# A change to a kernel

A Trainium2 kernel in raw Bass. Each change is traced through the code before it is run; then its result is given, and at the end why.

## The inputs

From the reference program:

~~~python
D_MODEL = 1024
BATCH = 1
SEQ = 128
DEPTH = 2
DEC_BATCH = 1
DEC_SEQ = 256
PAST_LEN = 128
GRID_W = 64
POOL_WIDTH = D_MODEL // 4
POOL_WINDOWS = (2, 4, 8, 16)
POOL_GROUPS = len(POOL_WINDOWS)
POOL_GC = POOL_WIDTH // POOL_GROUPS
ATTN_HEADS = 4
HEAD_DIM = 64
V_DIM = 2 * HEAD_DIM
ATTN_WIDTH = ATTN_HEADS * V_DIM
QK_WIDTH = ATTN_HEADS * 2 * HEAD_DIM
CONV_WIDTH = D_MODEL - POOL_WIDTH - ATTN_WIDTH
CONV_K = 31
MIX_WIDTH = POOL_WIDTH + ATTN_WIDTH + CONV_WIDTH
IN_WIDTH = POOL_WIDTH + 2 * QK_WIDTH + ATTN_WIDTH + 2 * CONV_WIDTH
AXIS_DIM = HEAD_DIM // 2
ROPE_THETA = 10000.0
N_GROUPS = 4
EXPERTS_PER_GROUP = 8
N_EXPERTS = N_GROUPS * EXPERTS_PER_GROUP
TOP_K = 2
EXPERT_FF = D_MODEL // 4
ALPHA = (2 * DEPTH) ** 0.25
BETA = (8 * DEPTH) ** -0.25
LN_EPS = 1e-5
Q_BLOCK = 128
kernel_name = "hybrid_pool_diffattn_conformer_hmoe_step"
~~~

The reference program's inputs, by name, type and shape:

~~~text
x_prompt: float32 [1, 128, 1024]
x_sample: float32 [1, 256, 1024]
cache_k: float32 [1, 2, 128, 4, 2, 64]
cache_v: float32 [1, 2, 128, 4, 128]
c: float32 [1, 1024]
c_ctx: float32 [1024]
w_mod: float32 [2, 1024, 6144]
b_mod: float32 [2, 6144]
w_in: float32 [2, 1024, 2304]
w_out: float32 [2, 1024, 1024]
pool_w: float32 [2, 4, 64, 64]
pool_scale: float32 [2, 256]
diff_lambda: float32 [2, 4, 64]
subln_g: float32 [2, 128]
conv_dw: float32 [2, 31, 256]
conv_ln_g: float32 [2, 256]
conv_ln_b: float32 [2, 256]
conv_pw: float32 [2, 256, 256]
ln1_g: float32 [2, 1024]
ln1_b: float32 [2, 1024]
ln2_g: float32 [2, 1024]
ln2_b: float32 [2, 1024]
router_grp: float32 [2, 1024, 4]
router_grp_b: float32 [2, 4]
router_exp: float32 [2, 1024, 32]
router_exp_b: float32 [2, 32]
w_gate: float32 [2, 32, 1024, 256]
w_up: float32 [2, 32, 1024, 256]
w_down: float32 [2, 32, 256, 1024]
~~~

## The kernel

This version passes the check below. Parts that the changes do not touch are left out, as marked.

~~~python
from contextlib import ExitStack
import math
import numpy as np
import concourse.bass as bass
from concourse import mybir
F32 = mybir.dt.float32
I32 = mybir.dt.int32
ALU = mybir.AluOpType
ACT = mybir.ActivationFunctionType
AX = mybir.AxisListType.X
ds = bass.ds
P = 128
D = 1024
DEPTH = 2
SEQ = 128
LAT = 256
PAST = 128
T = SEQ + LAT
NT = T // P
KD = D // P
GRID_W = 64
POOL = D // 4
HEADS = 4
HD = 64
VD = 2 * HD
QK = HEADS * 2 * HD
AW = HEADS * VD
CONV = D - POOL - AW
TAPS = 31
AXIS = HD // 2
NG = 4
EPG = 8
NE = NG * EPG
# ... lines 34 to 36 left out
PAIRS = 2 * T
ST = PAIRS // P
W = 96
PADDED = PAIRS + W
RING = 4
SLOT_COLS = 768
HALF = SLOT_COLS // 2
SLOT = KD * SLOT_COLS
NMOD = 6 * KD
# ... lines 46 to 52 stand in the diff
PP = 8
POOL_COLS = 2 * PP + SEQ + 2 * PP + LAT
# ... lines 55 to 69 left out
def shape_constants():
# ... lines 71 to 100 left out
    iota = np.concatenate([np.tile(np.arange(PAIRS), (P, 1)), c["tri"]], axis=1).astype(np.float32)
# ... lines 102 to 105 left out
    def __init__(self, sem, per_layer, step=1, credit=0):
        self.sem, self.per_layer, self.step, self.credit = sem, per_layer, step, credit
    def at(self, l, n):
        return (l * self.per_layer + n) * self.step + self.credit
class Steps:
    def __init__(self, signal):
        self.raised, self.n = signal, 0
    def add(self, ins):
        self.n += 1
        ins.then_inc(self.raised.sem, 1)
        return self.n
# ... lines 117 to 123 stand in the diff
            return ctx.enter_context(nc.sbuf_tensor(name, shape, dt))
        def signal(name, per_layer, step=1, credit=0):
            return Signal(ctx.enter_context(nc.semaphore(name)), per_layer, step, credit)
        ring = sb("ring", [P, RING, SLOT])
        tail = sb("tail", [P, KD * 256])
        xT = sb("xT", [P, KD, T])
        uT = sb("uT", [P, KD, T])
        XS = max(KD * PADDED, NT * (D + PAIRS) + 2 * PAIRS)
        arena = sb("arena", [P, 2 * XS])
        PTw = sb("PTw", [P, ST, T])
        cst = sb("cst", [P, sum(n for _, n in CONST_COLS)])
        pool_blk = sb("pool_blk", [P, 2, P])
        conv_pw = sb("conv_pw", [P, 2, CONV])
# ... lines 137 to 148 left out
        subg = sb("subg", [P, 1])
        epsc = sb("epsc", [P, 1])
        chunk_tab = sb("chunk_tab", [1, 2, MAX_ROUNDS * RING], I32)
# ... lines 152 to 154 left out
        C, at = {}, 0
# ... lines 156 to 158 left out
        ident = C["ident"]
# ... lines 160 to 165 left out
        (mixT, qT, kT, ckT), end = place(0, KD * T, HEADS * T, HEADS * T, HEADS * PAST)
        assert end <= XS
        (vrow, cv, ck_rows, apad, glu, cacc, probs, dw_rows), end = place(
            XS, NT * AW, AW, QK, 2 * POOL_COLS, 2 * GLU_COLS, 2 * CONV_N, 4 * T, CONV)
        assert end <= 2 * XS
        mixT = mixT.rearrange("p (m t) -> p m t", m=KD)
# ... lines 172 to 175 left out
        apad = apad.rearrange("p (c n) -> p c n", c=2)
# ... lines 177 to 182 stand in the diff
        aT = uflat[:, 0:2 * T].rearrange("p (b k q) -> p b k q", b=2, k=NT)
        orow = uflat[:, 2 * T:2 * T + NT * AW].rearrange("p (t h e) -> p t h e", t=NT, h=HEADS)
# ... lines 185 to 193 left out
        Pm = arena[:, XS + NT * D:XS + NT * D + NT * PAIRS].rearrange("p (t n) -> p t n", t=NT)
        Pw = arena[:, XS + NT * (D + PAIRS):XS + NT * (D + PAIRS) + 2 * PAIRS].rearrange("p (t n) -> p t n", t=2)
        assert XS + NT * (D + PAIRS) + 2 * PAIRS <= 2 * XS
        sg = tail[:, 0:4 * W].rearrange("p (b f n) -> p b f n", b=2, f=2)
        assert 8 * W <= PAIRS
# ... lines 199 to 207 stand in the diff
            v = arena[:, at[0]:at[0] + n]
# ... lines 209 to 222 stand in the diff
        bstat = sb("bstat", [P, NT, 6])
        cstat = sb("cstat", [P, NT, 4])
        rms = sb("rms", [P, 2, NT * HEADS])
        ps = ctx.enter_context(nc.psum_tensor("ps", [P, 8, 512], F32))
# ... lines 227 to 238 left out
        vec_copied = signal("vec_copied", 1)
# ... lines 240 to 245 left out
        iota_loaded = signal("iota_loaded", 1, 16)
        layer_x = signal("x_ready", KD)
        slot_done = [signal(f"slot_done{s}", USES[s], credit=1) for s in range(RING)]
        slot_loaded = [signal(f"slot_loaded{s}", USES[s], 32) for s in range(RING)]
# ... lines 250 to 255 left out
        mod_added = signal("mod_bias_added", MOD_STEPS)
# ... lines 257 to 271 left out
        prob_turned = signal("prob_turned", 12)
        prob_copied = signal("prob_copied", 12)
        o_ready = signal("o_ready", 12)
        o_copied = signal("o_copied", 12)
        pads_zero = signal("pads_zero", 1)
        logits_T = signal("logits_columns", 1)
        logits_copied = signal("logits_columns_copied", 1)
# ... lines 279 to 285 stand in the diff
        crow_ready = signal("conv_rows_turned", NT)
# ... lines 287 to 290 left out
        csil_ready = signal("conv_silu", 2)
        cpw_ready = signal("conv_pointwise", 2)
        mix_ready = signal("mix_tiles", KD)
# ... lines 294 to 296 left out
        z_ready = signal("z_ready", 2 * KD)
# ... lines 298 to 308 stand in the diff
        gdiff = signal("group_diff", 1)
        gexp = signal("group_exp", 1)
        ediff = signal("expert_diff", 1)
        eexp = signal("expert_exp", 1)
        assign_ready = signal("assignment", 1)
        ranks_ready = signal("ranks", 1)
        chunk_cols = signal("chunk_columns", 1)
        chunk_turned = signal("chunk_turned", 1)
        chunks_ready = signal("chunk_list", 1)
        P_ready = signal("gather_matrix", NT)
        Pw_ready = signal("weighted_matrix", NT)
        Pw_turned = signal("weighted_turned", 2 * NT)
        PT_ready = signal("unsort_matrix", 2 * NT)
# ... lines 322 to 340 left out
        def engine_wait(eng):
            def wait(sig, l, n, alone=False):
                eng.wait_ge(sig.sem, sig.at(l, n))
                if alone:
                    eng.nop(nofuse=True)
            return wait
        w_mod, w_in, w_out = g["w_mod"], g["w_in"], g["w_out"]
        q0, k0, v0, c0 = POOL, POOL + QK, POOL + 2 * QK, POOL + 2 * QK + AW
        slot = [ring[:, s, :].rearrange("p (k n) -> p k n", k=KD) for s in range(RING)]
        gate_w = [ring[:, s, 0:KD * FF].rearrange("p (k f) -> p k f", k=KD) for s in range(RING)]
# ... lines 351 to 358 stand in the diff
            return modT[:, i, v:v + 1]
        def vcol(name, i=0):
            return vec[:, VCOL[name] + i:VCOL[name] + i + 1]
        block = ctx.enter_context(nc.Block())
        @block.sync
        def _(sp):
# ... lines 365 to 369 left out
            with sp.Fori(0, DEPTH) as l:
                before = sp.value_load(before_tab[0:1, ds(l, 1)], min_val=0, max_val=DEPTH * MAX_ROUNDS)
                def load_slot(s, use, parts):
                    sp.wait_ge(slot_done[s].sem, before + l * USES[s] + (use + 1))
                    sp.nop(nofuse=True)
                    for dst, src in parts:
                        sp.dma_start(dst, src).then_inc(slot_loaded[s].sem, 16)
                def cols(w, a, b, k0_, k1_):
                    return w[ds(l, 1), k0_ * P:k1_ * P, a:b].rearrange("o (k p) n -> p (o k) n", p=P)
                h2 = KD // 2
                def load_mod(j):
# ... lines 381 to 387 stand in the diff
                load_slot(0, 1, [(slot[0][:, :, POOL:SLOT_COLS], cols(w_in, c0, c0 + 2 * CONV, 0, KD)),
                                 (slot[0][:, :, 0:POOL], cols(w_in, 0, POOL, 0, KD))])
# ... lines 390 to 396 left out
                sp.dma_start(tail_w, cols(w_out, SLOT_COLS, D, 0, KD)).then_inc(tail_loaded.sem, 16)
# ... lines 398 to 434 left out
                pool.dma_start(conv_pw[:], g["conv_pw"][ds(l, 1)].rearrange("o (k p) n -> p (o k) n", p=P)).then_inc(mix_loaded.sem, 16)
# ... lines 436 to 459 left out
        def _(pe):
# ... lines 461 to 475 left out
            with pe.Fori(0, DEPTH) as l:
                before = pe.value_load(before_tab[0:1, ds(l, 1)], min_val=0, max_val=DEPTH * MAX_ROUNDS)
                wait(layer_x, l, KD)
                def vectors():
                    wait(vec_loaded, l, len(VECS) + 2)
                    tr(ps[:, 6, 0:NVEC], vec_rows[:], ident[0:NVEC, 0:NVEC]).then_inc(vec_ready.sem, 1)
# ... lines 482 to 487 left out
                    mm(ps[:, 4, 0:1], C["ones"][0:1, :], lam_s[0:1, 3:4], start=True, stop=True).then_inc(lam_bc.sem, 1)
# ... lines 489 to 496 stand in the diff
                            s = (sa, sb_)[g_ // 2]
                            last = mm(ps[32 * g_:32 * (g_ + 1), bank, 0:HALF], both,
                                      slot[s][:, k, (g_ % 2) * HALF:(g_ % 2 + 1) * HALF],
                                      start=(k == 0), stop=(k == KD - 1), tile_position=(0, 32 * g_))
                            if k == KD - 1:
                                last.then_inc((slot_done[s] if g_ % 2 else mod_rows).sem, 1)
                def mod_turn(j, bank):
                    wait(mod_rows_copied, l, j + 1)
                    for i in range(GROUP_TILES):
                        last = tr(ps[:, bank, i * P:(i + 1) * P], mrow[:, j % 2, i * P:(i + 1) * P], ident)
                    last.then_inc(mod_turned.sem, 1)
# ... lines 508 to 541 left out
                pe.wait_ge(slot_loaded[1].sem, l * (32 * USES[1]) + 64)
                for n in range(8):
                    if n == 6:
                        pe.wait_ge(slot_loaded[2].sem, l * (32 * USES[2]) + 64)
# ... lines 546 to 548 left out
                for t in range(NT):
# ... lines 550 to 555 stand in the diff
                last.then_inc(ck_turned.sem, 1)
                wait(proj_act, l, 14)
                for h in range(HEADS):
                    last = tr(ps[:, 3, h * P:(h + 1) * P], kT[:, h, 0:SEQ], ident)
# ... lines 560 to 565 stand in the diff
                                  cacc[:, c, a:a + P], ident)
# ... lines 567 to 615 left out
                for u in range(NU + 3):
# ... lines 617 to 624 left out
                    if 2 <= u and u - 2 < NU:
# ... lines 626 to 648 stand in the diff
                for h in range(HEADS):
# ... lines 650 to 655 stand in the diff
                    if n == KD - 1:
# ... lines 657 to 671 stand in the diff
                    if m >= 1:
                        layer_norm(0, m - 1)
# ... lines 674 to 680 stand in the diff
                for t in range(NT):
                    last = tr(ps[:, 5, t * (NG + NE):(t + 1) * (NG + NE)], lgT[:, t * P:(t + 1) * P],
                              ident[0:NG + NE, 0:NG + NE])
                last.then_inc(logits_ready.sem, 1)
                for n in range(6):
# ... lines 686 to 688 left out
                    for m in range(4):
                        last = tr(ps[:, n % 4, m * P:(m + 1) * P], uT[:, 4 * h + m, t * P:(t + 1) * P], ident)
# ... lines 691 to 712 stand in the diff
                    for t in range(NT):
# ... lines 714 to 727 stand in the diff
                wait(chunks_ready, l, 1)
                rounds = pe.value_load(rounds_tab[0:1, ds(l, 1)], min_val=1, max_val=MAX_ROUNDS)
                with pe.Fori(0, rounds) as r:
                    done = (before + r) * RING
                    def gate_up(i):
                        off = pe.value_load(chunk_tab[0:1, 1, ds(r * RING + i, 1)], min_val=0, max_val=PAIRS)
                        pe.wait_ge(exp_loaded[i].sem, (before + r) * 48 + 48)
# ... lines 735 to 787 left out
        def _(act):
            wait = engine_wait(act)
            fn = nc.scalar.activation
            ID = ACT.Identity
            act.wait_ge(s_cin.sem, 32)
            fn(krow[0:8, 2 * P:4 * P], krow[0:8, 0:2 * P], ACT.Silu).then_inc(s_crow.sem, 1)
            for m in range(KD):
                act.wait_ge(s_xt.sem, m + 1)
                fn(xT[:, m, :], ps[:, m, 0:T], ID).then_inc(layer_x.sem, 1)
            act.wait_ge(s_cT.sem, 1)
            fn(sT[:, 0:2 * KD].rearrange("p (k v) -> p v k", v=2), ps[:, 0, 0:16].rearrange("p (v k) -> p v k", v=2), ID).then_inc(s_sT.sem, 1)
            act.wait_ge(s_ctl.sem, 4)
            with act.Fori(0, DEPTH) as l:
                before = act.value_load(before_tab[0:1, ds(l, 1)], min_val=0, max_val=DEPTH * MAX_ROUNDS)
                def modulate(m, shift, scale, sig):
                    for a, b, v in SEGS:
                        last = fn(uT[:, m, a:b], xT[:, m, a:b], ID, bias=mod(shift + m, v), scale=mod(scale + m, v))
# ... lines 805 to 812 stand in the diff
                wait(layer_x, l, KD)
                mod_rows_out(0, 0)
                mod_rows_out(1, 1)
                wait(lam_dot, l, 1)
                fn(lam_s[:, 0:2], lam_s[:, 0:2], ACT.Exp).then_inc(lam_exp.sem, 1)
# ... lines 818 to 830 left out
                for n in (0, 2):
# ... lines 832 to 834 left out
                    fn(glu[:, c, GLU_LAT:GLU_LAT + LAT], ps[:, n % 4, SEQ:T], ACT.Sigmoid).then_inc(proj_act.sem, 1)
                for n in (4, 5):
                    proj_wait(n)
                    fn(apad[:, n - 4, PP:PP + SEQ], ps[:, n % 4, 0:SEQ], ID)
                    fn(apad[:, n - 4, POOL_LAT:POOL_LAT + LAT], ps[:, n % 4, SEQ:T], ID).then_inc(proj_act.sem, 1)
                for n in range(8):
                    proj_wait(6 + n)
                    fn((qT if n < HEADS else kT)[:, n % HEADS, :], ps[:, (6 + n) % 4, 0:T], ID,
                       scale=HD ** -0.5 if n < HEADS else 1.0).then_inc(proj_act.sem, 1)
                wait(kv_free, l, 0)
# ... lines 845 to 850 stand in the diff
                fn(krow[:], ps[:, 3, :], ID).then_inc(ck_copied.sem, 1)
                wait(cln_var, l, 1)
                fn(cstat[:, :, 2], cstat[:, :, 1], ACT.Sqrt, bias=epsc[:]).then_inc(cln_sd.sem, 1)
                NU = HEADS * NT
                for u in range(NU + 3):
                    if 2 <= u and u - 2 < NU:
                        w_ = u - 2
                        n = P * (1 if w_ % NT == 0 else NT)
                        wait(prob_turned, l, w_ + 1)
                        if w_ >= 2:
                            wait(o_ready, l, w_ - 1)
                        fn(aT[:, w_ % 2].rearrange("p k q -> p (k q)")[:, 0:n], ps[:, 4 + w_ % 2, 0:n], ID).then_inc(prob_copied.sem, 1)
                    if u < NU:
                        n = SEQ if u % NT == 0 else LAT + PAST
                        wait(neg_max, l, u + 1)
                        if u >= 2:
                            wait(prob_turned, l, u - 1)
                        for m in range(2):
                            last = fn(probs[:, u % 2, m, 0:n], ps[:, 2 * (u % 2) + m, 0:n], ACT.Exp,
                                      bias=small[:, u % 2, m, 1:2], accum_out=small[:, u % 2, m, 2:3])
                        last.then_inc(scores_used.sem, 1)
# ... lines 872 to 898 stand in the diff
                    last.then_inc(gated.sem, 1)
# ... lines 900 to 909 stand in the diff
                        act.wait_ge(slot_done[3].sem, before + l * USES[3] + (2 + 1))
                    elif m == 7:
                        wait(tail_used, l, 1)
                    else:
# ... lines 914 to 926 stand in the diff
                fn(gtmp, gtmp, ACT.Exp).then_inc(gexp.sem, 1)
                wait(out_k, l, 2)
                for n in range(6):
                    t, h = n // 2, n % 2
# ... lines 931 to 947 stand in the diff
                    done = (before + r) * RING
                    def take(i):
# ... lines 950 to 952 left out
                        fn(YsT[:, 0:4, ds(off, W)], ps[:, 2 + 2 * (i % 2), 0:4 * W].rearrange("p (m n) -> p m n", m=4),
                           ID).then_inc(down_act.sem, 1)
# ... lines 955 to 975 left out
        def _(dve):
# ... lines 977 to 984 left out
            with dve.Fori(0, DEPTH) as l:
                before = dve.value_load(before_tab[0:1, ds(l, 1)], min_val=0, max_val=DEPTH * MAX_ROUNDS)
                own = Steps(dve_self)
                def after(n, alone=False):
                    wait(dve_self, l, n, alone)
# ... lines 990 to 1009 left out
                def mod_add(j, bank):
                    wait(mod_turned, l, j + 1)
                    src = ps[:, bank, 0:HALF].rearrange("p (i g r) -> p g i r", i=GROUP_TILES, g=4)[:, :, :, 0:2]
                    b0 = VCOL["b_mod"] + STEP_TILES * j
                    v.tensor_tensor(modT[:, STEP_TILES * j:STEP_TILES * (j + 1), :].rearrange("p (g i) v -> p g i v", g=4), src,
                                    vec[:, b0:b0 + STEP_TILES].rearrange("p (g i) -> p g i", g=4).unsqueeze(3)
                                    .to_broadcast([P, 4, GROUP_TILES, 2]), ALU.add).then_inc(mod_added.sem, 1)
# ... lines 1017 to 1072 left out
                for n in range(8):
# ... lines 1074 to 1080 left out
                    own.add(v.tensor_tensor(rope_t[:, b + 1, :], ps[:, 4 + n % 2, 0:LAT], C["sin"], ALU.mult))
                    after(own.n)
# ... lines 1083 to 1088 stand in the diff
                    own.add(v.bn_stats(bstat[:, t, :], src))
                after(own.n, alone=True)
# ... lines 1091 to 1105 left out
                NU = HEADS * NT
                for u in range(NU + 1):
                    if u < NU:
                        n = SEQ if u % NT == 0 else LAT + PAST
                        b = u % 2
                        wait(scores_ready, l, u + 1)
                        v.tensor_reduce(small[:, b, :, 1], ps[:, 2 * b:2 * b + 2, 0:n], AX, ALU.max,
# ... lines 1113 to 1120 stand in the diff
                        wait(scores_used, l, u)
                        own.add(v.reciprocal(small[:, b, :, 3], small[:, b, :, 2]))
# ... lines 1123 to 1126 left out
                        v.scalar_tensor_tensor(probs[:, b, 0, 0:n], probs[:, b, 1, 0:n], small[:, b, 1, 0:1],
                                               probs[:, b, 0, 0:n], ALU.mult, ALU.add).then_inc(prob_ready.sem, 1)
# ... lines 1129 to 1144 stand in the diff
                        wait(gated, l, o + m + 1)
                        v.scalar_tensor_tensor(uT[:, m, :], xT[:, m, :], ALPHA, uT[:, m, :], ALU.mult, ALU.add).then_inc(z_ready.sem, 1)
                    wait(mean_ready, l, which + 1)
                    wait(z_ready, l, o + KD)
                    for m in range(KD):
                        v.scalar_tensor_tensor(uT[:, m, :], ps[:, 4, 0:T], -1.0 / D, uT[:, m, :], ALU.mult, ALU.add).then_inc(centred.sem, 1)
                    wait(root_ready, l, which + 1)
                    own.add(v.reciprocal(ln_t[:, 0, :], ln_t[:, 1, :]))
                    after(own.n)
                    wait(centred, l, o + KD)
# ... lines 1155 to 1160 stand in the diff
                    return x.unsqueeze(1).to_broadcast([P, NT, n])
                def step(ins):
                    own.add(ins)
                    after(own.n)
# ... lines 1165 to 1174 left out
                v.tensor_tensor(gtmp, lg[:, :, 0:NG], bc(gmax, NG), ALU.subtract).then_inc(gdiff.sem, 1)
# ... lines 1176 to 1180 left out
                step(v.scalar_tensor_tensor(etmp, o1, -3 * BIG, el, ALU.mult, ALU.add))
# ... lines 1182 to 1187 stand in the diff
                wait(eexp, l, 1)
                step(v.tensor_scalar(rq, q, 1.0, None, ALU.add))
# ... lines 1190 to 1201 stand in the diff
                step(v.tensor_tensor_scan(cb[:, 0:NE], ones32, ce[:, 0:NE], 0.0, ALU.mult, ALU.add))
# ... lines 1203 to 1213 left out
                step(v.tensor_tensor(ce[:, 0:NE], ce[:, 0:NE], dd[:, 0:NE], ALU.mult))
# ... lines 1215 to 1233 stand in the diff
                    if t >= 1:
                        wait(Pw_ready, l, t)
                    tmp = tail[:, 0:PAIRS]
                    own.add(v.tensor_scalar(tmp, iota, s1[:, t:t + 1], w1[:, t:t + 1], ALU.is_equal, ALU.mult))
                    step(v.tensor_scalar(Pw[:, t % 2, :], iota, s2[:, t:t + 1], w2[:, t:t + 1], ALU.is_equal, ALU.mult))
                    v.tensor_tensor(Pw[:, t % 2, :], Pw[:, t % 2, :], tmp, ALU.add).then_inc(Pw_ready.sem, 1)
                own.add(v.memset(XsT[:, :, PAIRS:PADDED], 0.0))
                for k in range(KD):
                    wait(gath_ready, l, 2 * k + 2)
# ... lines 1243 to 1251 stand in the diff
                    def take(i):
                        off = dve.value_load(chunk_tab[0:1, 1, ds(r * RING + i, 1)], min_val=0, max_val=PAIRS)
                        dve.wait_ge(slot_done[i].sem, before + r + l * USES[i] + (USES[i] + 1 + 1))
# ... lines 1255 to 1278 left out
    def add(name, a):
        a = np.ascontiguousarray(a)
        arrays[f"in_{name}"] = a
        aps[name] = nc.dram_tensor(f"in_{name}", a.shape, mybir.dt.from_np(a.dtype), kind="ExternalInput").ap()
    for name in _INPUTS:
        add(name, inputs[name])
    table, iota, lam = shape_constants()
# ... lines 1286 to 1292 left out
~~~

## The check

Each version is built for the chip and then run in the instruction-level simulator with its race detector on. The run must end, and the outputs must be finite and agree with the reference within bounds. A version can fail by a data race, a semaphore race, a deadlock, NaN or inf, wrong values, a read of memory that it has not written, or a refusal by the build. The simulator fills memory that was never written with NaN and refuses most reads of bytes that still belong to an earlier tile. The race detector takes semaphore waits and drains, with what follows from them, as order. Queue order serves between TensorE's matmuls and transposes, except in the row-tile case below; on another engine it does not order a compute instruction's write after an earlier compute instruction's read, whatever the distance. It also counts as data races, when nothing orders them, two engines on one PSUM bank and 32-partition quadrant, reads included; two matmuls from different row tiles of one tiling mode into one bank and quadrant; and two Pool instructions in which different Q7 cores both read or both write the same 16 partitions, the cores being counted from each operand's start partition. A wait on an engine's compute instruction covers its earlier compute instructions. Most reads of SBUF or PSUM bytes last written under another tensor's name are refused, padding included.

## Change 1, to the kernel above

~~~diff
--- before.py
+++ after.py
@@ -46,7 +46,7 @@
 MOD_STEPS = 6 * D // (2 * SLOT_COLS)
 STEP_TILES = 2 * SLOT_COLS // P
 GROUP_TILES = STEP_TILES // 4
-USES = (4, 4, 2, 2)
+USES = (4, 3, 3, 2)
 MAX_CHUNKS = NE + (PAIRS - NE) // W
 MAX_ROUNDS = -(-MAX_CHUNKS // RING)
 BIG = 1e30
@@ -117,7 +117,7 @@
     def check(self):
         assert self.n == self.raised.per_layer, (self.raised.sem, self.n, self.raised.per_layer)
 ACT_STEPS = 0
-DVE_STEPS = 200
+DVE_STEPS = 199
 def build(nc, g, consts, iota_dram, lam_dram, y_prompt, y_sample, new_k, new_v):
     with ExitStack() as ctx:
         def sb(name, shape, dt=F32):
@@ -177,6 +177,7 @@
         glu = glu.rearrange("p (c n) -> p c n", c=2)
         cacc = cacc.rearrange("p (c n) -> p c n", c=2)
         csil = arena[:, XS + NT * AW + AW + QK + 2 * POOL_COLS:][:, 0:2 * T].rearrange("p (c n) -> p c n", c=2)
+        sq_out = cacc.rearrange("p c n -> p (c n)")[:, 0:6 * VD].rearrange("p (b n) -> p b n", b=6)
         probs = probs.rearrange("p (b m n) -> p b m n", b=2, m=2)
         rope_t = probs.rearrange("p b m n -> p (b m n)")[:, 0:4 * LAT].rearrange("p (b n) -> p b n", b=4)
         uflat = uT[:].rearrange("p m t -> p (m t)")
@@ -199,9 +200,9 @@
         hT = tail[:, 4 * W:8 * W].rearrange("p (b f n) -> p b f n", b=2, f=2)
         iota_tri = tail[:, PAIRS:2 * PAIRS + P]
         iota, tri = iota_tri[:, 0:PAIRS], iota_tri[:, PAIRS:]
-        ln_t = arena[:, XS + NT * AW:XS + NT * AW + 4 * T].rearrange("p (b n) -> p b n", b=4)
+        ln_t = arena[:, XS + NT * AW:XS + NT * AW + (2 + KD) * T].rearrange("p (b n) -> p b n", b=2 + KD)
         xrow = arena[:, 0:NT * D].rearrange("p (t n) -> p t n", t=NT)
-        RT_COLS = NT * (NG + NE) + 2 * NT * NG + 4 * NT * NE
+        RT_COLS = NT * (NG + NE) + NT * NG + 4 * NT * NE
         at = [0]
         def rts(*shape):
             n = int(np.prod(shape))
@@ -209,14 +210,16 @@
             at[0] += n
             return v if len(shape) == 1 else v.rearrange("p (a b) -> p a b", a=shape[0])
         lg = rts(NT, NG + NE)
-        og, gtmp = rts(NT, NG), rts(NT, NG)
+        og = rts(NT, NG)
         o1, o2 = rts(NT, NE), rts(NT, NE)
         etmp, asg = rts(NT, NE), rts(NT, NE)
         r3 = sb("r3", [P, 15, NT])
         gmax, gsum, gw, m1, m2, cm, q, s1, s2, w1, w2, rq, gcm, c1, c2 = [r3[:, i, :] for i in range(15)]
         assert at[0] == RT_COLS
-        tot, start, cb, le, dd, ce = [arena[:, RT_COLS + 33 * i:RT_COLS + 33 * (i + 1)] for i in range(6)]
-        lgT = arena[0:NG + NE, RT_COLS + 198:RT_COLS + 198 + T]
+        asg_flat = asg.rearrange("p t n -> p (t n)")
+        lgT = arena[0:NG + NE, RT_COLS:RT_COLS + T]
+        tot, start, cb, le, dd, ce = [tail[:, 2 * PAIRS + P + (NE + 1) * i:2 * PAIRS + P + (NE + 1) * (i + 1)] for i in range(6)]
+        gtmp = tail[:, 2 * PAIRS + P + 6 * (NE + 1):][:, 0:NT * NG].rearrange("p (a b) -> p a b", a=NT)
         chk = sb("chk", [P, 4])
         small = sb("small", [P, 2, 2, 4])
         rnd = sb("rnd", [P, MAX_ROUNDS + 1])
@@ -279,7 +282,7 @@
         conv_done = signal("conv_done", 1)
         pool_done = signal("pool_sums_done", 1)
         pool_ready = signal("pool_mixed", 2)
-        rms_var = signal("rms_mean_square", 1)
+        o_squared = signal("o_rows_squared", 12)
         rms_sd = signal("rms_root", 1)
         o_normed = signal("o_normed", 1)
         o_turned = signal("o_turned", HEADS)
@@ -298,11 +301,13 @@
         mean_ready = signal("mean_ready", 2)
         centred = signal("centred", 2 * KD)
         squared = signal("squared", 2 * KD)
-        sq_used = signal("squares_used", 2 * KD)
+        sq_used = signal("squares_summed", 2)
         root_ready = signal("root_ready", 2)
         normed = signal("normed", 2 * KD)
-        x_mid = signal("x_mid", KD)
-        u2_ready = signal("u2_ready", KD)
+        x_mid = signal("x_mid", KD // 2)
+        x_mid_dve = signal("x_mid_dve", KD // 2)
+        u2_act = signal("u2_act", KD // 2)
+        u2_dve = signal("u2_dve", KD // 2)
         logits_ready = signal("logits_ready", 1)
         urow_turned = signal("urow_turned", 6)
         urow_ready = signal("urow_ready", 6)
@@ -351,8 +356,9 @@
         up_w = [ring[:, s, KD * FF:2 * KD * FF].rearrange("p (k f) -> p k f", k=KD) for s in range(RING)]
         down_w = [ring[:, s, 2 * KD * FF:3 * KD * FF].rearrange("p (k n) -> p k n", k=2) for s in range(RING)]
         tail_w = tail[:].rearrange("p (k n) -> p k n", k=KD)
-        MOD_SLOTS = ((0, 1), (2, 3), (0, 1), (0, 1))
-        MOD_USE = (0, 0, 2, 3)
+        PW_TURNS = (8, 10, 14)
+        MOD_SLOTS = ((0, 1), (2, 3), (0, 1), (0, 2))
+        MOD_USE = ((0, 0), (0, 0), (2, 2), (3, 2))
         SEGS = ((0, SEQ, 1), (SEQ, T, 0))
         SH1, SC1, GA1, SH2, SC2, GA2 = [i * KD for i in range(6)]
         def mod(i, v):
@@ -381,7 +387,7 @@
                     for i in range(2):
                         s = MOD_SLOTS[j][i]
                         a = (2 * j + i) * SLOT_COLS
-                        load_slot(s, MOD_USE[j], [(slot[s][:, 0:h2, :], cols(w_mod, a, a + SLOT_COLS, 0, h2)),
+                        load_slot(s, MOD_USE[j][i], [(slot[s][:, 0:h2, :], cols(w_mod, a, a + SLOT_COLS, 0, h2)),
                                            (slot[s][:, h2:KD, :], cols(w_mod, a, a + SLOT_COLS, h2, KD))])
                 load_mod(0)
                 load_mod(1)
@@ -489,8 +495,8 @@
                 def mod_product(j, bank, ks):
                     sa, sb_ = MOD_SLOTS[j]
                     if ks[0] == 0:
-                        for s in (sa, sb_):
-                            pe.wait_ge(slot_loaded[s].sem, l * (32 * USES[s]) + 32 * (MOD_USE[j] + 1))
+                        for s, use in zip(MOD_SLOTS[j], MOD_USE[j]):
+                            pe.wait_ge(slot_loaded[s].sem, l * (32 * USES[s]) + 32 * (use + 1))
                     for k in ks:
                         both = sT[:, 2 * k:2 * k + 32]
                         for g_ in range(4):
@@ -550,6 +556,8 @@
                     project(14 + t, 2, 2 * P, rows=t, sig=slot_done[2] if t == NT - 1 else proj_ready)
                     if t == 0:
                         rotate(7)
+                        mod_product(2, 7, range(KD))
+                mod_turn(2, 7)
                 wait(proj_act, l, 13)
                 for h in range(HEADS):
                     last = tr(ps[:, 2, h * P:(h + 1) * P], ck_rows[:, h * P:(h + 1) * P], ident)
@@ -560,6 +568,8 @@
                 last.then_inc(ck_turned.sem, 1)
                 wait(conv_done, l, 1)
                 for t in range(NT):
+                    if t == 2:
+                        wait(mod_added, l, 3)
                     a = 0 if t == 0 else CONV_LAT + (t - 1) * P
                     for c in range(2):
                         last = tr(ps[:, 6 + t // 2, (t % 2) * CONV + c * P:(t % 2) * CONV + (c + 1) * P],
@@ -626,23 +636,10 @@
                         turn(u - 2)
                     if u >= 3:
                         values(u - 3)
-                    if u in (3, 4):
-                        mod_product(2, 7, range(4 * (u - 3), 4 * (u - 3) + 4))
-                    elif u == 6:
-                        mod_turn(2, 7)
-                    elif u in (8, 9):
-                        if u == 8:
-                            wait(mod_added, l, 3)
-                        mod_product(3, 7, range(4 * (u - 8), 4 * (u - 8) + 4))
-                    elif u == 11:
+                    if u in (5, 6):
+                        mod_product(3, 7, range(4 * (u - 5), 4 * (u - 5) + 4))
+                    elif u == 9:
                         mod_turn(3, 7)
-                wait(csil_ready, l, 2)
-                wait(prob_copied, l, NU)
-                for n in range(2):
-                    for c in range(2):
-                        last = mm(ps[:, 4 + n, 0:T], conv_pw[:, c, n * P:(n + 1) * P], csil[:, c, :],
-                                  start=(c == 0), stop=(c == 1))
-                    last.then_inc(cpw_ready.sem, 1)
                 wait(o_normed, l, 1)
                 wait(mod_added, l, MOD_STEPS)
                 wait(mix_ready, l, 2)
@@ -650,6 +647,12 @@
                     for t in range(NT):
                         last = tr(ps[:, (6 + h) % 8, t * P:(t + 1) * P], orow[:, t, h, :], ident)
                     last.then_inc(o_turned.sem, 1)
+                wait(csil_ready, l, 2)
+                for n in range(2):
+                    for c in range(2):
+                        last = mm(ps[:, 4 + n, 0:T], conv_pw[:, c, n * P:(n + 1) * P], csil[:, c, :],
+                                  start=(c == 0), stop=(c == 1))
+                    last.then_inc(cpw_ready.sem, 1)
                 def layer_norm(which, n):
                     wait(z_ready, l, which * KD + n + 1)
                     last = mm(ps[:, 4, 0:T], C["ones"], uT[:, n, :], start=(n == 0), stop=(n == KD - 1))
@@ -657,15 +660,16 @@
                         last.then_inc(mean_ready.sem, 1)
                         for m in range(KD):
                             wait(squared, l, which * KD + m + 1)
-                            last = mm(ps[:, 5, 0:T], C["ones"], ln_t[:, 2 + m % 2, :], start=(m == 0), stop=(m == KD - 1))
-                            last.then_inc(sq_used.sem, 1)
-                wait(mix_ready, l, KD)
+                            last = mm(ps[:, 5, 0:T], C["ones"], ln_t[:, 2 + m, :], start=(m == 0), stop=(m == KD - 1))
+                        last.then_inc(sq_used.sem, 1)
                 pe.wait_ge(slot_loaded[3].sem, l * (32 * USES[3]) + 64)
                 wait(tail_loaded, l, 1)
                 for m in range(KD):
                     if m >= 4:
                         wait(gated, l, m - 3)
                     for k in range(KD):
+                        if m == 0 and k >= 2:
+                            wait(mix_ready, l, k + 1)
                         wt = slot[3][:, k, m * P:(m + 1) * P] if m < 6 else tail_w[:, k, (m - 6) * P:(m - 5) * P]
                         last = mm(ps[:, m % 4, 0:T], wt, mixT[:, k, :], start=(k == 0), stop=(k == KD - 1))
                     last.then_inc({5: slot_done[3], 7: tail_used}.get(m, y1_ready).sem, 1)
@@ -674,7 +678,7 @@
                 layer_norm(0, KD - 1)
                 wait(rt_loaded, l, 4)
                 for k in range(KD):
-                    wait(u2_ready, l, k + 1)
+                    wait(u2_dve if k % 2 else u2_act, l, k // 2 + 1)
                     last = mm(ps[0:NG + NE, 6, 0:T], router_w[:, k, :], uT[:, k, :], start=(k == 0), stop=(k == KD - 1))
                 last.then_inc(logits_T.sem, 1)
                 wait(logits_copied, l, 1, alone=True)
@@ -691,22 +695,32 @@
                     last.then_inc(urow_turned.sem, 1)
                 wait(assign_ready, l, 1)
                 wait(iota_loaded, l, 1)
-                for t in range(NT):
-                    mm(ps[:, 7, 0:NE], C["ones"], asg[:, t, :], start=(t == 0), stop=(t == NT - 1))
-                for t in range(NT):
-                    o = ps[:, 7, NE * (t + 1):NE * (t + 2)]
-                    for s in range(t):
-                        mm(o, C["ones"], asg[:, s, :], start=(s == 0), stop=False)
-                    last = mm(o, tri, asg[:, t, :], start=(t == 0), stop=True)
+                mm(ps[:, 7, 0:NT * NE], tri, asg_flat, start=True, stop=False, skip_group_check=True)
+                for n in range(NT, 0, -1):
+                    last = mm(ps[:, 7, (NT + 1 - n) * NE:(NT + 1) * NE], C["ones"], asg_flat[:, 0:n * NE], start=False,
+                              stop=(n == 1), skip_group_check=True)
                 last.then_inc(ranks_ready.sem, 1)
-                wait(chunk_cols, l, 1)
-                for i in range(2):
-                    last = tr(ps[0:1, 6, i * P:(i + 1) * P], chk[:, i:i + 1], ident)
-                last.then_inc(chunk_turned.sem, 1)
                 wait(urow_ready, l, 6)
                 wait(P_ready, l, NT)
+                def chunk_turn():
+                    wait(chunk_cols, l, 1)
+                    for i in range(2):
+                        last = tr(ps[0:1, 6, i * P:(i + 1) * P], chk[:, i:i + 1], ident)
+                    last.then_inc(chunk_turned.sem, 1)
+                def weighted_turn(t):
+                    wait(Pw_ready, l, t + 1)
+                    if t >= 1:
+                        wait(PT_ready, l, 2 * t)
+                    for h in range(2):
+                        for s in range(3):
+                            last = tr(ps[:, 4 + h, s * P:(s + 1) * P], Pw[:, t % 2, (3 * h + s) * P:(3 * h + s + 1) * P], ident)
+                        last.then_inc(Pw_turned.sem, 1)
                 for n in range(2 * KD):
                     k, h = n // 2, n % 2
+                    if n == 5:
+                        chunk_turn()
+                    if n in PW_TURNS:
+                        weighted_turn(PW_TURNS.index(n))
                     if n >= 4:
                         wait(xs_act if h == 0 else xs_dve, l, k - 1)
                     a, b = (0, 512) if h == 0 else (512, PAIRS)
@@ -714,14 +728,6 @@
                         last = mm(ps[:, n % 4, 0:b - a], urow[:, t, k * P:(k + 1) * P], Pm[:, t, a:b],
                                   start=(t == 0), stop=(t == NT - 1))
                     last.then_inc(gath_ready.sem, 1)
-                for n in range(2 * NT):
-                    t, h = n // 2, n % 2
-                    wait(Pw_ready, l, t + 1)
-                    if n >= 2:
-                        wait(PT_ready, l, n - 1)
-                    for s in range(3):
-                        last = tr(ps[:, 4 + n % 2, s * P:(s + 1) * P], Pw[:, t % 2, (3 * h + s) * P:(3 * h + s + 1) * P], ident)
-                    last.then_inc(Pw_turned.sem, 1)
                 wait(xs_act, l, KD)
                 wait(xs_dve, l, KD)
                 wait(PT_ready, l, 2 * NT)
@@ -805,8 +811,8 @@
                     last.then_inc(sig.sem, 1)
                 def mod_rows_out(j, bank):
                     wait(mod_rows, l, 2 * j + 2)
-                    for s in MOD_SLOTS[j]:
-                        act.wait_ge(slot_done[s].sem, before + l * USES[s] + (MOD_USE[j] + 1 + 1))
+                    for s, use in zip(MOD_SLOTS[j], MOD_USE[j]):
+                        act.wait_ge(slot_done[s].sem, before + l * USES[s] + (use + 1 + 1))
                     if j >= 2:
                         wait(mod_turned, l, j - 1)
                     fn(mrow[:, j % 2, :], ps[:, bank, 0:HALF], ID).then_inc(mod_rows_copied.sem, 1)
@@ -845,6 +851,8 @@
                 for t in range(NT):
                     proj_wait(14 + t)
                     fn(vrow[:, t, :], ps[:, (14 + t) % 4, 0:AW], ID).then_inc(proj_act.sem, 1)
+                    if t == 1:
+                        mod_rows_out(2, 7)
                 wait(ck_turned, l, 1)
                 fn(ckT, ps[:, 2, :].rearrange("p (h t) -> p h t", h=HEADS), ID).then_inc(ck_copied.sem, 1)
                 wait(ck_turned, l, 2)
@@ -872,27 +880,31 @@
                     if u >= 3:
                         w_ = u - 3
                         wait(o_ready, l, w_ + 1)
-                        fn(orow[:, w_ % NT, w_ // NT, :], ps[:, 6, 0:VD], ID).then_inc(o_copied.sem, 1)
-                    if u == 5:
-                        mod_rows_out(2, 7)
-                    elif u == 10:
+                        h, t = w_ // NT, w_ % NT
+                        if w_ >= 6:
+                            wait(o_squared, l, w_ - 5)
+                        fn(sq_out[:, w_ % 6, :], ps[:, 6, 0:VD], ACT.Square,
+                           accum_out=rms[:, 0, t * HEADS + h:t * HEADS + h + 1]).then_inc(o_squared.sem, 1)
+                        fn(orow[:, t, h, :], ps[:, 6, 0:VD], ID).then_inc(o_copied.sem, 1)
+                    if u == 7:
                         mod_rows_out(3, 7)
+                    if u == NU + 1:
+                        wait(vec_copied, l, 1)
+                        for c in range(2):
+                            wait(pool_ready, l, c + 1)
+                            fn(mixT[:, c, :], ps[:, c, 0:T], ID, scale=vcol("pool_scale", c)).then_inc(mix_ready.sem, 1)
+                wait(o_squared, l, NU)
+                fn(rms[:, 1, :], rms[:, 0, :], ACT.Sqrt, bias=epsc[:], scale=1.0 / VD).then_inc(rms_sd.sem, 1)
                 for c in range(2):
                     wait(cback, l, c + 1)
                     fn(csil[:, c, :], ps[:, 2 + c, 0:T], ACT.Silu, bias=vcol("conv_ln_b", c),
                        scale=vcol("conv_ln_g", c)).then_inc(csil_ready.sem, 1)
-                wait(vec_copied, l, 1)
-                for c in range(2):
-                    wait(pool_ready, l, c + 1)
-                    fn(mixT[:, c, :], ps[:, c, 0:T], ID, scale=vcol("pool_scale", c)).then_inc(mix_ready.sem, 1)
-                wait(rms_var, l, 1)
-                fn(rms[:, 1, :], rms[:, 0, :], ACT.Sqrt, bias=epsc[:], scale=1.0 / VD).then_inc(rms_sd.sem, 1)
+                for h in range(HEADS):
+                    wait(o_turned, l, h + 1)
+                    fn(mixT[:, 2 + h, :], ps[:, (6 + h) % 8, 0:T], ID, scale=subg[:]).then_inc(mix_ready.sem, 1)
                 for c in range(2):
                     wait(cpw_ready, l, c + 1)
                     fn(mixT[:, 6 + c, :], ps[:, 4 + c, 0:T], ID).then_inc(mix_ready.sem, 1)
-                for h in range(HEADS):
-                    wait(o_turned, l, h + 1)
-                    fn(mixT[:, 2 + h, :], ps[:, (6 + h) % 8, 0:T], ID, scale=subg[:]).then_inc(mix_ready.sem, 1)
                 def gate_tile(m, gate):
                     for a, b, v in SEGS:
                         last = fn(uT[:, m, a:b], ps[:, m % 4, a:b], ID, scale=mod(gate + m, v))
@@ -900,10 +912,8 @@
                 def squares_root(which):
                     for m in range(KD):
                         wait(centred, l, which * KD + m + 1)
-                        if m >= 2:
-                            wait(sq_used, l, which * KD + m - 1)
-                        fn(ln_t[:, 2 + m % 2, :], uT[:, m, :], ACT.Square).then_inc(squared.sem, 1)
-                    wait(sq_used, l, which * KD + KD)
+                        fn(ln_t[:, 2 + m, :], uT[:, m, :], ACT.Square).then_inc(squared.sem, 1)
+                    wait(sq_used, l, which + 1)
                     fn(ln_t[:, 1, :], ps[:, 5, 0:T], ACT.Sqrt, bias=epsc[:], scale=1.0 / D).then_inc(root_ready.sem, 1)
                 for m in range(KD):
                     if m == 5:
@@ -914,13 +924,14 @@
                         wait(y1_ready, l, m + 1 - (m > 5))
                     gate_tile(m, GA1)
                 squares_root(0)
-                for m in range(KD + 1):
-                    if m < KD:
+                for i in range(KD // 2 + 1):
+                    if i < KD // 2:
+                        m = 2 * i
                         wait(normed, l, m + 1)
                         fn(xT[:, m, :], uT[:, m, :], ID, bias=vcol("ln1_b", m), scale=vcol("ln1_g", m)).then_inc(x_mid.sem, 1)
-                    if m >= 1:
-                        wait(x_mid, l, m)
-                        modulate(m - 1, SH2, SC2, u2_ready)
+                    if i >= 1:
+                        wait(x_mid, l, i)
+                        modulate(m - 2 if i < KD // 2 else m, SH2, SC2, u2_act)
                 wait(logits_T, l, 1)
                 fn(lgT, ps[0:NG + NE, 6, 0:T], ID, bias=router_b[:]).then_inc(logits_copied.sem, 1)
                 wait(gdiff, l, 1)
@@ -931,17 +942,17 @@
                     wait(urow_turned, l, n + 1)
                     dst = urow[:, t, :].rearrange("q (k p) -> q p k", k=KD)[:, h * 64:(h + 1) * 64, :]
                     fn(dst, ps[:, n % 4, :].rearrange("q (p k) -> q p k", k=KD), ID).then_inc(urow_ready.sem, 1)
-                    if n == 0:
-                        wait(ediff, l, 1)
-                        fn(q, q, ACT.Exp).then_inc(eexp.sem, 1)
+                wait(ediff, l, 1)
+                fn(q, q, ACT.Exp).then_inc(eexp.sem, 1)
                 for k in range(KD):
+                    if 2 * k in PW_TURNS:
+                        t = PW_TURNS.index(2 * k)
+                        for h in range(2):
+                            wait(Pw_turned, l, 2 * t + h + 1)
+                            fn(PTw[:, 3 * h:3 * h + 3, t * P:(t + 1) * P],
+                               ps[:, 4 + h, 0:3 * P].rearrange("p (s q) -> p s q", s=3), ID).then_inc(PT_ready.sem, 1)
                     wait(gath_ready, l, 2 * k + 1)
                     fn(XsT[:, k, 0:512], ps[:, (2 * k) % 4, 0:512], ID).then_inc(xs_act.sem, 1)
-                for n in range(2 * NT):
-                    t, h = n // 2, n % 2
-                    wait(Pw_turned, l, n + 1)
-                    fn(PTw[:, 3 * h:3 * h + 3, t * P:(t + 1) * P],
-                       ps[:, 4 + n % 2, 0:3 * P].rearrange("p (s q) -> p s q", s=3), ID).then_inc(PT_ready.sem, 1)
                 wait(chunks_ready, l, 1)
                 rounds = act.value_load(rounds_tab[0:1, ds(l, 1)], min_val=1, max_val=MAX_ROUNDS)
                 with act.Fori(0, rounds) as r:
@@ -1083,6 +1094,7 @@
                     v.tensor_tensor(x, rope_t[:, b, :], rope_t[:, b + 1, :], ALU.add).then_inc(roped.sem, 1)
                     for _ in range(6):
                         conv_step()
+                mod_add(2, 7)
                 for t in range(NT):
                     src = ps[:, 6 + t // 2, (t % 2) * CONV:(t % 2 + 1) * CONV]
                     wait(crow_ready, l, max(t + 1, 2))
@@ -1113,8 +1125,6 @@
                                         negate=True).then_inc(neg_max.sem, 1)
                     if u == 1:
                         conv_norm()
-                    if u == 8:
-                        mod_add(2, 7)
                     if u >= 1:
                         b = (u - 1) % 2
                         n = SEQ if (u - 1) % NT == 0 else LAT + PAST
@@ -1129,16 +1139,17 @@
                 mod_add(3, 7)
                 mod_scale(MOD_STEPS, SC2)
                 wait(o_copied, l, NU)
-                wait(prob_turned, l, NU)
-                sq = probs.rearrange("p b m n -> p (b m n)").rearrange("p (u e) -> p u e", e=VD)
                 o3 = orow.rearrange("p t h e -> p (t h) e")
-                own.add(v.tensor_tensor(sq, o3, o3, ALU.mult))
-                after(own.n)
-                v.tensor_reduce(rms[:, 0, :], sq, AX, ALU.add).then_inc(rms_var.sem, 1)
                 wait(rms_sd, l, 1)
                 own.add(v.reciprocal(rms[:, 0, :], rms[:, 1, :]))
                 after(own.n)
                 v.tensor_tensor(o3, o3, rms[:, 0, :].unsqueeze(2).to_broadcast([P, NT * HEADS, VD]), ALU.mult).then_inc(o_normed.sem, 1)
+                def modulate_dve(m, scale, shift, given, n, sig):
+                    wait(given, l, n)
+                    for a, b, w_ in SEGS:
+                        last = v.tensor_scalar(uT[:, m, a:b], xT[:, m, a:b], mod(scale + m, w_), mod(shift + m, w_),
+                                               ALU.mult, ALU.add)
+                    last.then_inc(sig.sem, 1)
                 def residual_norm(which):
                     o = which * KD
                     for m in range(KD):
@@ -1155,6 +1166,13 @@
                     for m in range(KD):
                         v.tensor_tensor(uT[:, m, :], uT[:, m, :], ln_t[:, 0, :], ALU.mult).then_inc(normed.sem, 1)
                 residual_norm(0)
+                for m in range(1, KD, 2):
+                    wait(normed, l, m + 1)
+                    v.tensor_scalar(xT[:, m, :], uT[:, m, :], vcol("ln1_g", m), vcol("ln1_b", m), ALU.mult,
+                                    ALU.add).then_inc(x_mid_dve.sem, 1)
+                    if m >= 3:
+                        modulate_dve(m - 2, SC2, SH2, x_mid_dve, m // 2, u2_dve)
+                modulate_dve(KD - 1, SC2, SH2, x_mid_dve, KD // 2, u2_dve)
                 def bc(x, n):
                     return x.unsqueeze(2).to_broadcast([P, NT, n])
                 def bt(x, n):
@@ -1182,6 +1200,22 @@
                 first_max(etmp, NE, m2, c2, o2)
                 v.tensor_tensor(asg, o1, o2, ALU.add).then_inc(assign_ready.sem, 1)
                 v.tensor_tensor(q, m2, m1, ALU.subtract).then_inc(ediff.sem, 1)
+                wait(ranks_ready, l, 1)
+                step(v.tensor_copy(tot[:, 0:NE], ps[:, 7, NT * NE:(NT + 1) * NE]))
+                ones32 = C["ones"][:, 0:NE]
+                step(v.tensor_tensor_scan(start[:, 0:NE], ones32, tot[:, 0:NE], 0.0, ALU.mult, ALU.add))
+                step(v.tensor_tensor(start[:, 0:NE], start[:, 0:NE], tot[:, 0:NE], ALU.subtract))
+                step(v.tensor_tensor(etmp, ps[:, 7, NE:NE * (1 + NT)].rearrange("p (t n) -> p t n", t=NT),
+                                     bt(start[:, 0:NE], NE), ALU.add))
+                own.add(v.tensor_tensor(o1, o1, etmp, ALU.mult))
+                step(v.tensor_tensor(o2, o2, etmp, ALU.mult))
+                own.add(v.tensor_reduce(s1, o1, AX, ALU.add))
+                step(v.tensor_reduce(s2, o2, AX, ALU.add))
+                wait(iota_loaded, l, 1)
+                for t in range(NT):
+                    step(v.tensor_scalar(Pm[:, t, :], iota, s1[:, t:t + 1], None, ALU.is_equal))
+                    v.scalar_tensor_tensor(Pm[:, t, :], iota, s2[:, t:t + 1], Pm[:, t, :], ALU.is_equal,
+                                           ALU.add).then_inc(P_ready.sem, 1)
                 wait(gexp, l, 1)
                 step(v.tensor_reduce(gsum, gtmp, AX, ALU.add))
                 step(v.reciprocal(gw, gsum))
@@ -1190,12 +1224,7 @@
                 step(v.reciprocal(cm, rq))
                 step(v.tensor_tensor(w1, gw, cm, ALU.mult))
                 step(v.tensor_tensor(w2, w1, q, ALU.mult))
-                wait(ranks_ready, l, 1)
-                step(v.tensor_copy(tot[:, 0:NE], ps[:, 7, 0:NE]))
                 own.add(v.memset(le[:, NE:NE + 1], 0.0))
-                ones32 = C["ones"][:, 0:NE]
-                step(v.tensor_tensor_scan(start[:, 0:NE], ones32, tot[:, 0:NE], 0.0, ALU.mult, ALU.add))
-                step(v.tensor_tensor(start[:, 0:NE], start[:, 0:NE], tot[:, 0:NE], ALU.subtract))
                 step(v.tensor_scalar(ce[:, 0:NE], tot[:, 0:NE], 0.0, None, ALU.is_gt))
                 for j in range(1, -(-T // W)):
                     step(v.scalar_tensor_tensor(ce[:, 0:NE], tot[:, 0:NE], float(W * j), ce[:, 0:NE], ALU.is_gt, ALU.add))
@@ -1215,19 +1244,6 @@
                 step(v.tensor_reduce(chk[:, 2:3], ce[:, 0:NE], AX, ALU.add))
                 step(v.tensor_scalar(chk[:, 3:4], C["kk"], float(W), chk[:, 2:3], ALU.mult, ALU.add))
                 v.tensor_scalar(chk[:, 1:2], chk[:, 3:4], float(PAIRS), None, ALU.min).then_inc(chunk_cols.sem, 1)
-                step(v.tensor_tensor(etmp, ps[:, 7, NE:NE * (1 + NT)].rearrange("p (t n) -> p t n", t=NT),
-                                     bt(start[:, 0:NE], NE), ALU.add))
-                own.add(v.tensor_tensor(o1, o1, etmp, ALU.mult))
-                step(v.tensor_tensor(o2, o2, etmp, ALU.mult))
-                own.add(v.tensor_reduce(s1, o1, AX, ALU.add))
-                step(v.tensor_reduce(s2, o2, AX, ALU.add))
-                wait(chunk_turned, l, 1)
-                v.tensor_copy(chunk_tab[:], ps[0:1, 6, 0:2 * P].rearrange("p (i n) -> p i n", i=2)[:, :, 0:MAX_ROUNDS * RING]).then_inc(chunks_ready.sem, 1)
-                wait(iota_loaded, l, 1)
-                for t in range(NT):
-                    step(v.tensor_scalar(Pm[:, t, :], iota, s1[:, t:t + 1], None, ALU.is_equal))
-                    v.scalar_tensor_tensor(Pm[:, t, :], iota, s2[:, t:t + 1], Pm[:, t, :], ALU.is_equal,
-                                           ALU.add).then_inc(P_ready.sem, 1)
                 def weighted(t):
                     if t >= 2:
                         wait(Pw_turned, l, 2 * (t - 1))
@@ -1243,9 +1259,12 @@
                     if k == 0:
                         after(own.n)
                     v.tensor_copy(XsT[:, k, 512:PAIRS], ps[:, (2 * k + 1) % 4, 0:PAIRS - 512]).then_inc(xs_dve.sem, 1)
-                    if 1 <= k <= 2:
-                        weighted(k - 1)
-                weighted(2)
+                    if k == 2:
+                        wait(chunk_turned, l, 1)
+                        v.tensor_copy(chunk_tab[:], ps[0:1, 6, 0:2 * P].rearrange("p (i n) -> p i n", i=2)
+                                      [:, :, 0:MAX_ROUNDS * RING]).then_inc(chunks_ready.sem, 1)
+                    if k in (1, 2, 4):
+                        weighted((1, 2, 4).index(k))
                 rounds = dve.value_load(rounds_tab[0:1, ds(l, 1)], min_val=1, max_val=MAX_ROUNDS)
                 with dve.Fori(0, rounds) as r:
                     done = (before + r) * RING
~~~

### Trace

1. Hunks in order.
- USES becomes (4, 3, 3, 2) and DVE_STEPS 199.
- `sq_out` views 768 columns of `cacc`.
- `ln_t` grows to 10 rows of T.
- RT_COLS drops one NT*NG. `gtmp` and the six 33-column chunk vectors move to `tail`, and `lgT` moves to RT_COLS.
- Semaphores: `o_squared` (12), `sq_used` (2), `x_mid`/`x_mid_dve`, `u2_act`/`u2_dve`.
- MOD_SLOTS/MOD_USE: step 3 uses slots 0 and 2.
- Modulation step 2 moves into the V projection, bank 7; step 3 moves to u = 5, 6, 9.
- Pool mixes move to u == 13 on ACT, and the conv pointwise matmuls move behind the o transposes.
- Layer-norm squares use separate rows, and the second modulation is split between ACT and DVE.
- Rank matmuls in bank 7 are rewritten over `asg_flat`.
- `chunk_turn` and `weighted_turn` enter the gather loop. On DVE the rank and Pm steps move ahead of the weights and the chunk list.

2. Slot counts. Slot 0 serves mod0, w_in, mod2, mod3: four uses. Slot 1 serves mod0, use 1, mod2: three. Slot 2 serves mod1, V use 1, mod3: three. Slot 3 has two. For j=3, PE waits `slot_loaded[0]` at 32*4 = 128 and `slot_loaded[2]` at 32*3 = 96, each per layer. ACT waits `use + 1 + 1`, so 5 and 4 with the credit of 1. These equal the uses done plus one. The SP lines that order the middle loads are left out.

3. Can step 2 deadlock in the V loop? PE issues project(14), rotate(7), mod_product(2), project(15), project(16), then `mod_turn(2, 7)`, which waits `mod_rows_copied` 3. ACT copies 14 and 15 and then runs `mod_rows_out(2, 7)`, waiting `mod_rows` 6 and `slot_done`, both raised by the product already issued. ACT does not need project(16) first. DVE runs `mod_add(2, 7)` after rope. PE waits `mod_added` 3 before t == 2 writes bank 7. The bank is handed over at each turn.

4. Is bank 7 free at u = 5? `conv_norm` runs on DVE at u == 1, ahead of the first `prob_ready`; PE turns that tile at u = 2. `turn` itself is left out, but ACT's wait on `prob_turned` and DVE's signal show the chain. Step 3 therefore follows the conv reads. `mod_rows_out(3, 7)` at ACT u = 7 waits for work PE issues at u = 6, and PE's `mod_turn(3, 7)` at u = 9 needs only what ACT copies at 7.

5. Squares of o. w_ = h*NT + t, and the accumulator column is t*HEADS + h, matching `"p t h e -> p (t h) e"`. Slot reuse at w_ = 6 waits `o_squared` 1, which is slot 0's earlier write. The root waits for `o_squared` 12. Bank 6 is released by `o_copied`, raised after both reads. The sizes are 6*128 = 768 columns; `cacc` is read by PE before `crow_ready`. Where the normalised conv rows live is left out, so nothing is concluded from them.

6. ACT waits `pool_ready` at u = 13. By then it has raised `o_copied` 11 and `prob_copied` 12, which PE's last values need, so PE can finish its loop whichever trip holds the pool matmuls. After the loop ACT supplies root, `csil` and the o tiles, and PE consumes the o turns before `csil_ready`. `mixT` reads k = 0..7 wait `mix_ready` k+1, in ACT's order 0,1,2..5,6,7.

7. `ln_t` is now 3840 columns from XS+1536. It covers glu, cacc and the start of probs. ACT squares start only after `centred`, hence after all eight residual products of PE, which follow the csil and probs readers. Row m+2 is unique per m, so one `sq_used` per norm suffices. Pm lies over rows 4 to 9, but DVE writes it long after `root_ready`, which follows the PE reads.

8. Split modulation. DVE: m=1 raises `x_mid_dve` 1; m=3 raises 2, then modulates tile 1 at wait 1; m=7 then tile 5 at wait 3; tile 7 at wait 4. ACT: i=1 modulates tile 0, i=3 tile 4, i=4 tile 6. Router waits are k//2+1 on the matching semaphore. `tensor_scalar` has mult by scale and add of shift, in that argument order. Coverage is complete.

9. Tail space: iota_tri ends at 768*2+128 = 1664; six times 33 gives 1862; `gtmp` ends at 1874, under 2048. Does XsT overwrite live routing data? XsT starts only after `P_ready`, and the DVE lines printed after it use `gtmp`, `tot`, `start` and `r3` values, none in arena.

10. Rank matmuls. Bank 7, blocks of 32 columns. The first: `tri` times all three tiles into 0:96, start=True, so block t = tri·asg_t. n=3: `(NT + 1 - n) * NE` = 32, into 32:128, adding ones·asg0, asg1, asg2 to blocks 1, 2, 3. n=2: into 64:128, adding asg0, asg1 to blocks 2, 3. n=1: into 96:128, adding asg0. Only block 3 meets clear bits at n=3, and it is overwritten, then accumulated, as the Trainium skill's PSUM page gives the written bits. Result: block 0 = ranks of tile 0, block 1 = tile 1, block 2 = tile 2, block 3 = totals.

11. Do the readers follow that layout? `tot` reads `ps[:, 7, NT * NE:(NT + 1) * NE]`, columns 96:128: totals, correct. The ranks are read by
`etmp, ps[:, 7, NE:NE * (1 + NT)]`, columns 32:128, blocks 1, 2, 3. That was the old layout, with totals in block 0. Now tile 0 gets the ranks of tile 1, tile 1 those of tile 2, and tile 2 gets the expert totals with no rank of its own.

12. Effect. For every tile-2 token choosing expert e, s1 or s2 = start + tot, one constant position for all of them. Pm then has several ones in one column, urow rows are summed there, and other positions stay empty. The position is also in the next expert's span, or 768 (no column) for the last. Pw uses the same s1 and s2, so the unsort returns another expert's output over summed rows. All operands stay finite; bank columns are all written. Nothing later restores the ranks.

13. Gather loop. n=5 waits `chunk_cols`, which DVE raises before its XsT work. n=8 waits `Pw_ready` 1, raised after gath 4. ACT at k=4 takes Pw_turned 1 and 2, giving PT_ready 2 for n=10. DVE k=4 needs gath 10 and Pw_turned 2; PE n=14 then has Pw_ready 3. No cycle. `chunk_tab` needs `chunk_turned` at k=2, after n=5. The step count falls by one for the removed square, which gives 199.

14. Weighing. Steps 2 to 9 and 13 show no unordered access or cycle in printed lines; the unseen conv row buffer leaves a small chance of a race. Step 11 is certain on every schedule: the rank read is one block off the new layout. The forecast is that the run ends and its finite outputs disagree with the reference.

Verdict before the run: it gives wrong values (chance of passing: 3 in 100).

### Result

The version failed with a data race.

~~~text
PsumBankConflict: PSUM bank conflict (core 0): Activation READ(ps) and the earlier PE WRITE(ps) both use PSUM bank 0, partitions 0-31, and nothing orders them: the earlier instruction is PE instruction #454 and engine Activation is only synchronized with PE instructions through #443.
Prior Instruction I-1273 :  PE Matmult wait:S[mix_tiles]>=R[PE_tmp_886] out=[dt.float32@ps_set:[[4096, 128], [1, 384]]] in=[dt.float32@arena_set+1152:[[13824, 128], [1, 384]], dt.float32@ring_set+20736:[[24576, 128], [1, 128]]] start_tensor_calc=False stop_tensor_calc=False tile_size=(128, 128) tile_position=(0, 0) 
Current Instruction I-2594 : ACT Activation wait:S[o_turned]>=R[Activation_tmp_2591] out=[dt.float32@arena_set+1536:[[13824, 128], [1, 384]]] in=[dt.float32@ps_set:[[4096, 128], [1, 384]], 0, dt.float32@subg_set:[[1, 128], [1, 1]], 0] func=ActivationFunctionType.Identity  update:S[mix_tiles]++1
~~~

## Trying a fix

ACT's read of bank 0, out arena+1536 (mixT tile 4), is o head 2, turned into bank (6 + 2) % 8. PE #454 reads mixT tile 3 (arena+1152) for m == 0, output bank 0. PE is ordered there only after mix_ready 4, while the bank-0 reader raises mix_ready 5. Replacing the wait for KD by per-k waits starting at k == 2 lets products k = 0 to 3 overwrite the turned head. The repair here holds even k = 0 for count 5; this keeps the early start and the banks. Bank 1 is safe, since m == 1 follows count 8. A second fault stands behind it, found in step 11: ranks now lie in columns 0:96, but etmp reads 32:128; the read must move one block down.

~~~diff
--- before.py
+++ after.py
@@ -669,6 +669,6 @@
                         wait(gated, l, m - 3)
                     for k in range(KD):
-                        if m == 0 and k >= 2:
-                            wait(mix_ready, l, k + 1)
+                        if m == 0:
+                            wait(mix_ready, l, max(k + 1, 5))
                         wt = slot[3][:, k, m * P:(m + 1) * P] if m < 6 else tail_w[:, k, (m - 6) * P:(m - 5) * P]
                         last = mm(ps[:, m % 4, 0:T], wt, mixT[:, k, :], start=(k == 0), stop=(k == KD - 1))
@@ -1206,5 +1206,5 @@
                 step(v.tensor_tensor_scan(start[:, 0:NE], ones32, tot[:, 0:NE], 0.0, ALU.mult, ALU.add))
                 step(v.tensor_tensor(start[:, 0:NE], start[:, 0:NE], tot[:, 0:NE], ALU.subtract))
-                step(v.tensor_tensor(etmp, ps[:, 7, NE:NE * (1 + NT)].rearrange("p (t n) -> p t n", t=NT),
+                step(v.tensor_tensor(etmp, ps[:, 7, 0:NT * NE].rearrange("p (t n) -> p t n", t=NT),
                                      bt(start[:, 0:NE], NE), ALU.add))
                 own.add(v.tensor_tensor(o1, o1, etmp, ALU.mult))
~~~

Count 5 follows ACT's reads of both pool tiles and of heads 0 to 2, so bank 0 is free at k = 0; ACT reaches it without any output product, so no cycle arises. Products k = 5 to 7 still wait for 6 to 8. The rank read gets blocks 0 to 2, the totals stay in block 3, and the step count is unchanged. The risk left is a further fault after the first stop, in left-out routing or chunk lines sharing arena or tail. Chance of passing: 85 in 100.

The patched version passed the check.

The pass confirms both hunks together; neither was run alone, and the patched version was not run on a chip. The patch cures both faults. The first hunk gives up the overlap of the m = 0 products for k = 0 to 3 with ACT's copies up to head 2. Another place is the bank choice: with `(m + 2) % 4` in the products and in `gate_tile`, m = 0 would write bank 2, free once `csil_ready` stands at 2. That version was not run.

## Why change 1 failed

Two engines on one PSUM bank and quadrant need an order: the check above says so, and the Trainium skill's PSUM page says that such a collision raises an error on trn2 and that colliding reads mostly return wrong data. `wait(mix_ready, l, KD)` gave that order before the change. Even without overlap in time, k = 0 with `start=(k == 0)` can overwrite the transposed tile before ACT copies it, so a chip could give wrong values too (not run). For the second fault the rule is that a reader's columns have to follow the layout that the matmuls write.

The trace in hindsight. Step 6 went wrong. It matched the `mixT` reads to `wait(mix_ready, l, k + 1)` and stopped at the input operands. It never compared the output, `ps[:, m % 4, 0:T]`, with ACT's source, `ps[:, (6 + h) % 8, 0:T]`. For the operands its counts hold: k = 0 and 1 are covered by the `wait(mix_ready, l, 2)` ahead of the o transposes.

Step 14's "no unordered access" in printed lines is therefore false, and so is its forecast that the run ends with finite outputs: the race detector stopped it.

Steps 10 and 11 found a real second fault by the code: the rank read is one block off. The race stopped the run first, so its wrong values were not seen.

Step 7's list of what `ln_t` covers leaves out `cv`, `ck_rows` and `apad`, which come first after `vrow`.

To carry over. When one wait ahead of an accumulation is split into waits per input tile, check what else it guarded: the first matmul also writes its output bank, so every earlier access of that bank and quadrant by another engine must be ordered before k = 0, by this wait or by another.
